# A change to a kernel

A Trainium2 kernel in raw Bass. Each change is traced through the code before it is run; then its result is given, and at the end why.

## The inputs

From the reference program:

~~~python
D_MODEL = 1024
BATCH = 1
SEQ = 256
DEPTH = 1
CHUNK = 64
D_CONV = D_MODEL
CONV_WIDTH = 31
D_SGU = D_MODEL
SGU_BLOCK = 128
SGU_GROUPS = 8
SGU_GROUP_DIM = D_SGU // SGU_GROUPS
D_IN = 2 * D_CONV + 2 * D_SGU + 2 * D_MODEL
SPLITS = (D_CONV, 2 * D_CONV, 2 * D_CONV + 2 * D_SGU, 2 * D_CONV + 2 * D_SGU + D_MODEL)
N_EXPERTS = 32
TOP_K = 4
D_EXPERT = D_MODEL
SWIGLU_LIMIT = 7.0
SWIGLU_ALPHA = 1.702
MOE_BLOCK = 128
LN_EPS = 1e-5
DEEPNORM_ALPHA = float((2 * DEPTH) ** 0.25)
DEEPNORM_BETA = float((8 * DEPTH) ** -0.25)
DEPTH_2 = 2
N_MIXERS = 2
N_POOL_LAYERS = (DEPTH_2 + 1) // 2
N_GDN_LAYERS = DEPTH_2 // 2
PLE_DIM = 256
D_FF = 4 * D_MODEL
POOL_WINDOWS = (2, 4, 8, 16)
N_POOL_GROUPS = len(POOL_WINDOWS)
POOL_GROUP = D_MODEL // N_POOL_GROUPS
GDN_HEADS = 8
GDN_HEAD_DIM = 128
GDN_KEY_DIM = GDN_HEADS * GDN_HEAD_DIM
GDN_VAL_DIM = GDN_HEADS * GDN_HEAD_DIM
GDN_CONV_DIM = 2 * GDN_KEY_DIM + GDN_VAL_DIM
CONV_WIDTH_2 = 4
RMS_EPS = 1e-6
L2_EPS = 1e-6
def setup_inputs(seed=0):
    out = dict(first_inputs(seed))
    for name, value in second_inputs(seed + 1).items():
        if name != "x":
            out[name + "_2"] = value
    return out
def setup_inputs(seed=0):
    import zlib
    import numpy as np
    out = dict(_drawn_inputs(seed))
    spreads = {}
    factors = {'b_mod': 4.473,
     'b_in': 8.0,
     'conv_b': 8.0,
     'ln_a_g': 8.0,
     'ln_a_b': 33.121,
     'b_a': 23.851,
     'ln_v_g': 8.0,
     'ln_v_b': 38.342,
     'b_s': 7.676,
     'b_b': 25.721,
     'b_out': 8.0,
     'b_router': 22.125,
     'b_gu': 8.0,
     'b_dn': 8.0,
     'post2_b': 3.048,
     'pool_b_2': 4.198,
     'gdn_norm_w_2': 25.824,
     'ple_gate_b_2': 8.0}
    for name, (base, spread) in spreads.items():
        noise = np.random.default_rng([zlib.crc32(name.encode()), seed]).standard_normal(out[name].shape)
        drawn = base * np.exp(spread * noise) if base else spread * noise
        out[name] = __import__('jax').numpy.asarray(drawn.astype(out[name].dtype))
    for name, factor in factors.items():
        out[name] = (out[name] * factor).astype(out[name].dtype)
    return out
~~~

## The kernel

This version passes the check below. Parts that the changes do not touch are left out, as marked.

~~~python
from contextlib import ExitStack
import concourse.bass as bass
from concourse import mybir
F32 = mybir.dt.float32
F32R = mybir.dt.float32r
BF16 = mybir.dt.bfloat16
I32 = mybir.dt.int32
ALU = mybir.AluOpType
ACT = mybir.ActivationFunctionType
AX = mybir.AxisListType
P = 128
BANKS = 8
BANK = 512
# ... lines 14 to 29 left out
def build(nc, A, out):
    S, D = A["x"].shape[1], A["x"].shape[2]
# ... lines 32 to 36 left out
    NE = A["w_router"].shape[2]
# ... lines 38 to 50 left out
    with ctx:
# ... lines 52 to 58 left out
        area_base = -(-nc.sbuf_base // 32) * 32
        area = sb("area", [P, 11 * 2048])
        area_r = nc.alloc_sbuf_tensor_at("area_r", [P, 11 * 2048], F32R, offset=area_base)
        apad = sb("apad", [P, ND, PADC + S])
        norm_bc = sb("norm_bc", [P, 2 * D])
        gain_bc, bias_bc = norm_bc[:, 0:D], norm_bc[:, D:2 * D]
        g2_bc = sb("g2_bc", [P, D])
        cols = sb("cols", [P, BANK])
        ident = sb("ident", [P, P])
        ones = sb("ones", [P, P])
        minus_half = sb("minus_half", [P, 8])
        before = sb("before", [P, P])
        upto = sb("upto", [P, P])
        chunk_ones = sb("chunk_ones", [P, P])
        decay_mask = sb("decay_mask", [P, P])
        level = sb("level", [P, 6, P])
        slot_row = sb("slot_row", [P, NBLK, 2, BLK])
        slot_int = g2_bc[:, 0:NBLK * 2 * BLK].bitcast(I32)
        inv_pos = sb("inv_pos", [P, 16])
        expert_hot = sb("expert_hot", [96, NE + 1], BF16)
        expert_sel = sb("expert_sel", [96, BLK], BF16)
        cond = sb("cond", [P, ND, 32])
        modc = sb("modc", [P, 48])
        sc1p = sb("sc1p", [P, ND])
        sc2p = sb("sc2p", [P, ND])
        stats = sb("stats", [P, NT, NH, 6])
        mv = sb("mv", [P, NT, 2])
        rstd = sb("rstd", [P, NT])
        w_router = sb("w_router_sb", [P, ND, NE])
        router_bc = sb("router_bc", [P, NE])
        rt = sb("rt", [P, 10, NT, NE])
        top8 = sb("top8", [P, NT, 8])
        rsum = sb("rsum", [P, NT])
        counts = sb("counts", [1, NE], I32)
        gateT = sb("gateT", [NE, S])
        place = sb("place", [P, NT, NE + 3])
        gate_of = sb("gate_of", [P, NT, NE])
        sm = sb("sm", [P, 16, NT, HEADS])
        alog_bc = sb("alog_bc", [P, HEADS])
        dt_bc = sb("dt_bc", [P, HEADS])
        normw_bc = sb("normw_bc", [P, P])
        w_ba = rt[:, 0:2, :, :].rearrange("p i t (k n) -> p (i t k) n", n=2 * HEADS)
        banks = [ctx.enter_context(nc.psum_tensor(f"bank{i}", [P, BANK], F32)) for i in range(BANKS)]
        def a(i, w=1):
            return area[:, i * 2048:(i + w) * 2048]
        def feat(i):
            return a(i).rearrange("p (m t) -> p m t", t=S)
        def tok(i):
            return a(i).rearrange("p (t d) -> p t d", d=D)
        def half(i, j):
            return area[:, i * 2048 + j * 1024:i * 2048 + (j + 1) * 1024].rearrange("p (h d) -> p h d", d=P)
        def feat_r(i):
            return area_r[:, i * 2048:(i + 1) * 2048].rearrange("p (m t) -> p m t", t=S)
        def tok_r(i):
            return area_r[:, i * 2048:(i + 1) * 2048].rearrange("p (t d) -> p t d", d=D)
        x_tok = tok(0)
        X_HIGH, X_LOW = 1, 9
        HID = 2
        HID_HIGH = (10, 7, 8, X_HIGH)
        def unit(w, kq, c):
            return w[UK * P * kq:UK * P * (kq + 1), BANK * c:BANK * (c + 1)].rearrange("(k p) n -> p k n", p=P)
        def fours(w, cs):
            return [unit(w, kq, c) for c0 in cs for kq in range(2) for c in range(c0, c0 + 4)]
        def slabs(w, cs):
            return [unit(w, kq, c) for c in cs for kq in range(w.shape[0] // (UK * P))]
        w_mod, w_in = A["w_mod"][0], A["w_in"][0]
        gdn_in, gdn_out = A["gdn_w_in_2"][0], A["gdn_w_out_2"][0]
        C = D // BANK
        stream = []
        def add(name, units):
            stream.extend((name, u) for u in units)
        mod2_halves = fours(w_mod, (4, 8))
        def add_slab(name, w, c):
            add(name, slabs(w, (c,)))
# ... lines 133 to 141 stand in the diff
        add_slab("v_1", w_in, 3 * C + 1)
        add_mod2(1)
        add_mod2(2)
        add_slab("u_0", w_in, 2 * C)
        add_mod2(3)
        add_slab("u_1", w_in, 2 * C + 1)
        add_slab("g_a_0", w_in, 4 * C)
        add_slab("g_a_1", w_in, 4 * C + 1)
        add_slab("g_b_0", w_in, 5 * C)
        add_slab("g_b_1", w_in, 5 * C + 1)
        add("w_b", slabs(A["w_b"][0], range(C)))
        add("w_a", slabs(A["w_a"][0], range(C)))
        add("w_out", slabs(A["w_out"][0], range(C)))
        PRE = len(stream)
        for i in range(2):
            if i == 1:
                add("qkv", slabs(gdn_in, range(0, 3 * C)))
                add("z", slabs(gdn_in, range(3 * C, 4 * C)))
                add("gdn_out", slabs(gdn_out, range(C)))
            add(f"gate{i}", slabs(A["ple_gate_w_2"][i], range(C)))
            add(f"w1_{i}", slabs(A["mlp_w1_2"][i], range(DFF // BANK)))
            add(f"w2_{i}", [unit(A["mlp_w2_2"][i], kq, c) for kq in range(DFF // (UK * P)) for c in range(C)])
        first_unit = {}
        for n, (name, _) in enumerate(stream):
            first_unit.setdefault(name, n)
        DN_ORDER = (0, 2, 1, 3)
        NGU, NU = ND, ND + len(DN_ORDER)
        GU_SLOTS = tuple(range(NGU))
        DN_SLOTS = ((8, 9, 10, 11), (12, 13, 14, 15))
        slot_area = [ring[:, u, :, :].rearrange("p k n -> p (k n)") for u in range(RING)] + \
                    [a(9), a(10), a(5), a(8), a(1), a(4), a(6), a(7), norm_bc[:, :]]
        ER = NU + len(DN_SLOTS[1])
        PRE_SLOTS = dict(mod1=tuple(range(8)), a_gate_0=(8, 9), a_gate_1=(0, 1), a_val_0=(2, 3), a_val_1=(0, 1),
                         v_0=(2, 3), v_1=(0, 1), u_0=(2, 3), u_1=(0, 1), g_a_0=(2, 3), g_a_1=(0, 1),
                         g_b_0=(2, 3), g_b_1=(0, 1), w_b=(2, 3, 0, 1), w_a=(4, 5, 6, 7), w_out=(8, 9, 10, 11),
# ... lines 177 to 183 stand in the diff
            for i in range(len(PRE_SLOTS[name])):
                used_at[first_unit[name] + i] = len(used_at) + 1
        for name in PRE_PARTS:
            for i in range(2):
                split_at[first_unit[name] + i] = len(split_at)
        split_unit_of = {i: n for n, i in split_at.items()}
        def pair_slots(i):
            return RING2 + 2 * (i % SPLITS), RING2 + 2 * (i % SPLITS) + 1
        pre_slot, pre_landed, pre_loads, held = {}, {}, [0] * len(slot_area), {}
        slot_freed, pair_freed = {}, {}
        for n in range(PRE):
            slot = PRE_SLOTS[stream[n][0]][n - first_unit[stream[n][0]]]
            pre_slot[n] = slot
            slot_freed[n] = held.get(slot)
            pre_loads[slot] += 1
            pre_landed[n] = 16 * pre_loads[slot]
            if n in split_at:
                i = split_at[n]
                held[slot] = ("split", i + 1)
                pair_freed[i] = [held[x] for x in pair_slots(i) if x in held]
                for x in pair_slots(i):
                    held[x] = ("used", used_at[n])
            else:
                held[slot] = ("used", used_at[n])
        def expert_slot(j, u):
            return GU_SLOTS[u] if u < NGU else DN_SLOTS[j][u - NGU]
        def expert_landed(g, j, u):
            earlier = pre_loads[expert_slot(j, u)]
            if u < NGU:
                return g * (16 * EG) + 16 * (earlier + j + 1)
            return g * 16 + 16 * (earlier + 1)
        load_order = [(0, u) for u in range(NGU)] + [(0, u) for u in range(NGU, NU)]
        for e in range(1, NE):
            load_order += [(e, u) for u in range(NGU, NU)] + [(e, u) for u in range(NGU)]
        LATE = {name: n - PRE for name, n in first_unit.items() if n >= PRE}
        def slot_of(n):
            return pre_slot[n] if n < PRE else (n - PRE) % RING2
        def landed_count(n):
            if n < PRE:
                return pre_landed[n]
            return 16 * (pre_loads[slot_of(n)] + NE + (n - PRE) // RING2 + 1)
        def unit_high(i):
            return ring_r[:, RING2 + 2 * (i % SPLITS), :, :]
        def unit_low(i):
            return ring_r[:, RING2 + 2 * (i % SPLITS) + 1, :, :]
        assert RING2 + 2 * SPLITS == RING
        def split_unit(eng, i, part):
            raw = ring[:, i % RING2, :, :]
            if part == "high":
                eng.wait_ge(w_full[i % RING2], landed_count(PRE + i))
                eng.wait_ge(w_used, PRE + NU * NE + max(i - SPLITS + 1, 0))
                nc.scalar.activation(unit_high(i), raw, ACT.Copy).then_inc(w_high, 1)
            else:
                eng.wait_ge(w_high, i + 1)
                nc.vector.tensor_tensor(unit_low(i), raw, unit_high(i), ALU.subtract).then_inc(w_split, 1)
        def split_early(eng, i, part):
            n = split_unit_of[i]
            raw = ring[:, slot_of(n), :, :]
            if part == "high":
                eng.wait_ge(w_full[slot_of(n)], landed_count(n))
                for kind, count in pair_freed[i]:
                    eng.wait_ge(w_used if kind == "used" else early_split, count)
                nc.scalar.activation(unit_high(i), raw, ACT.Copy).then_inc(early_high, 1)
            else:
                eng.wait_ge(early_high, i + 1)
                nc.vector.tensor_tensor(unit_low(i), raw, unit_high(i), ALU.subtract).then_inc(early_split, 1)
        class EarlySplitter:
            def __init__(self, eng, part):
                self.eng, self.part, self.next = eng, part, 0
            def below(self, end):
                for i in range(self.next, end):
                    split_early(self.eng, i, self.part)
                self.next = max(self.next, end)
        class Splitter:
            def __init__(self, eng, part):
                self.eng, self.part, self.next = eng, part, 0
            def below(self, end):
                for i in range(self.next, min(end, len(stream) - PRE)):
                    split_unit(self.eng, i, self.part)
                self.next = max(self.next, end)
        first_group, total = {}, [0]
        def group(name, n, align=None):
            while align is not None and total[0] % BANKS != align:
# ... lines 267 to 274 stand in the diff
        group("moe", 4, align=0)
        group("pooled", 4)
        group("pool_tok", 4)
        for i in range(2):
            if i == 1:
                group("x4T", 4)
                for s in range(6):
                    group(f"qkv{s}", 2)
                    if s:
                        group(f"qkvT{s - 1}", 2)
                group("z0", 2)
                group("ba", 1)
                group("qkvT5", 2)
                def ahead(n, *names):
                    for name, k in (("g_col", 1), ("g_row", 2), ("kT", 2), ("qT", 2), ("kbT", 2), ("AT", 2),
                                    ("qkT", 2), ("oT", 2)):
                        if name in names:
                            group(f"{name}.{n}", k)
                ahead(0, "kT", "qT")
                group("z1", 2)
                ahead(0, "g_col", "g_row", "kbT", "AT", "qkT")
                beside = {2: ("g_col", "g_row", "kT"), 3: ("qT", "kbT"), 4: ("AT",), 5: ("qkT",)}
                for n in range(NT):
                    group(f"X1.{n}", 2)
                    for s in range(1, 6):
                        group(f"T{s}.{n}", 2)
                        group(f"XX{s}.{n}", 4 if s < 5 else 2)
                        if n == 0 and s in beside:
                            ahead(1, *beside[s])
                        if n == 1 and s == 4:
                            ahead(0, "oT")
                    group(f"u.{n}", 2)
                    group(f"wT.{n}", 2)
                    for c in range(2):
                        if 2 * n + c > 0:
                            group(f"wS.{n}.{c}", 2)
                        if 2 * n + c < 3:
                            group(f"S.{n}.{c}", 2)
                        group(f"o.{n}.{c}", 2)
                group("gdn_out", 4)
                ahead(1, "oT")
            group(f"xT_{i}", 4)
            group(f"pT_{i}", 1)
            group(f"gate_{i}", 4)
            group(f"proj_{i}", 4)
            group(f"w1_{i}", 2 * DFF // BANK)
            group(f"w2_{i}", 4)
        def G(name, i=0):
            return first_group[name] + i
        def bank(g):
            return banks[g % BANKS]
        used, at = {}, [0] * BANKS
        order = []
        for name, g0 in first_group.items():
            order.append((name, g0))
        names = [n for n, _ in order]
        sizes = {}
# ... lines 332 to 338 stand in the diff
                used[g] = at[g % BANKS]
        bank_full = [sem(f"bank_full{i}") for i in range(BANKS)]
        bank_free = [sem(f"bank_free{i}") for i in range(BANKS)]
        def claim(pe, g):
            if used[g] > 1:
                pe.wait_ge(bank_free[g % BANKS], used[g] - 1)
        def full(eng, g):
            eng.wait_ge(bank_full[g % BANKS], used[g])
        def emptied(eng, g):
            eng.wait_ge(bank_free[g % BANKS], used[g])
        def fills(ins, g):
            ins.then_inc(bank_full[g % BANKS], 1)
        def empties(ins, g):
            ins.then_inc(bank_free[g % BANKS], 1)
        w_full = [sem(f"w_full{u}") for u in range(len(slot_area))]
        early_high, early_split = sem("early_high"), sem("early_split")
        h_high, h_low = sem("h_high"), sem("h_low")
        w_used = sem("w_used")
        w_high, w_split = sem("w_high"), sem("w_split")
        x_high = sem("x_high")
        alpha_done = sem("alpha_done")
        hid_high = sem("hid_high")
        root_asked, root_given = sem("root_asked"), sem("root_given")
        x_in = sem("x_in")
        packs_in = sem("packs_in")
        ws_in = sem("ws_in")
        rows_in = sem("rows_in")
        bc_in = sem("bc_in")
        bc_used = sem("bc_used")
        b_out_in = sem("b_out_in")
        b_s_in = sem("b_s_in")
        g1_ready = sem("g1_ready")
        late_in = sem("late_in")
        consts = sem("consts")
        pool_step = sem("pool_step")
        dve_step = sem("dve_step")
        act_step = sem("act_step")
        conv_step = sem("conv_step")
        mix_biased = sem("mix_biased")
        cond_ready = sem("cond_ready")
        wsT_ready = sem("wsT_ready")
        mod1_ready = sem("mod1_ready")
        hid_ready = sem("hid_ready")
        mod2_ready = sem("mod2_ready")
        xn_ready = sem("xn_ready")
        conv_ready = sem("conv_ready")
        v_ready = sem("v_ready")
        m_ready = sem("m_ready")
        route_ready = sem("route_ready")
        bgu_ready = sem("bgu_ready")
        areas_free = sem("areas_free")
        moe_pe, moe_dve, moe_act = sem("moe_pe"), sem("moe_dve"), sem("moe_act")
        diag_ready = sem("diag_ready")
        scaled = sem("scaled")
        alpha_x = sem("alpha_x")
        gate_biased = sem("gate_biased")
        ffn_in = sem("ffn_in")
        windows_ready = sem("windows_ready")
        x_ready = sem("x_ready")
        cpad_ready = sem("cpad_ready")
        silu_ready = sem("silu_ready")
        conv4_ready = sem("conv4_ready")
        gdn_dve = sem("gdn_dve")
        gdn_act = sem("gdn_act")
        u_ready = sem("u_ready")
        next_ready, g_row_exp = sem("next_ready"), sem("g_row_exp")
        pe_mark = sem("pe_mark")
        out_done = sem("out_done")
        COL, c0 = {}, 0
        for name, n in (("c", ND), ("b_mod", 48), ("b_in", 48), ("conv_b", ND), ("ln_a_g", ND), ("ln_a_b", ND),
                        ("b_a", ND), ("b_b", ND), ("b_out", ND),
                        ("gdn_conv", 3 * ND * GTAPS), ("conv_w", TAPS * ND)):
            COL[name] = c0
            c0 += n
        assert c0 <= BANK
# ... lines 414 to 416 left out
        ws_raw, wsT = half(9, 0), half(9, 1)
        mod_row = area[:, 9 * 2048:9 * 2048 + 1024].rearrange("p (r n) -> p r n", n=BANK)
        row8 = area[0:1, 10 * 2048:10 * 2048 + D]
        def col(name, i):
            return cols[:, COL[name] + i:COL[name] + i + 1]
# ... lines 422 to 495 left out
        def experts(eng, steps, overflow, last_block):
            head = {eng.engine: 0} if steps is PE else None
# ... lines 498 to 507 left out
        FIRST = [b for b in range(BANKS // 2, BANKS) if b != G("gateT") % BANKS][:2]
# ... lines 509 to 555 left out
        def _(pool):
# ... lines 557 to 620 left out
            pool.wait_ge(w_used, used_at[first_unit["mod2_3"] + 3])
# ... lines 622 to 625 left out
            for e in range(4):
                emptied(pool, G("convT", e))
                emptied(pool, G("mix", e))
# ... lines 629 to 685 left out
        def _(pe):
# ... lines 687 to 704 left out
            def feature_major(name, gname, xT, n_slab, first=0, unit0=0):
                n0 = first_unit[name] + unit0
# ... lines 707 to 721 left out
            def token_major(name, gname, lhs, n_slab, bias=None, first=0):
                n0 = first_unit[name]
                for s in range(n_slab):
                    u = [unit_ready(n0 + 2 * s), unit_ready(n0 + 2 * s + 1)]
                    for t in range(NT):
                        g = G(gname, NT * (first + s) + t)
                        claim(pe, g)
                        if bias is not None:
                            mm(bank(g)[:, :], ones[0:1, :], bias[0:1, BANK * (first + s):BANK * (first + s + 1)],
                               start=True, stop=False)
                        for k in range(ND):
                            ins = mm(bank(g)[:, :], lhs(k, t), u[k // UK][:, k % UK, :],
                                     start=k == 0 and bias is None, stop=k == ND - 1)
# ... lines 735 to 754 left out
            def feature_major_early(name, gname, xs, gi, x_half=lambda h: None):
                feature_major_parts(lambda h: early_unit(split_at[first_unit[name] + h]), gname, xs, gi, x_half)
# ... lines 757 to 759 left out
                    x_half(h)
                    u = unit_parts(h)
                    for q in range(2):
                        if h == 0:
                            claim(pe, gs[q])
                        for m in range(2):
                            c = (2 * q + m) * P
                            for k in range(UK):
                                ins = three(bank(gs[q])[:, m * S:(m + 1) * S],
                                            parts_of(u, k, slice(c, c + P)),
                                            parts_of(xs, UK * h + k, slice(None)),
                                            h == 0 and m == 0 and k == 0, h == 1 and m == 1 and k == UK - 1)
                        if h == 1:
                            fills(ins, gs[q])
                    if h == 0:
                        ins.then_inc(w_used, 1)
                    else:
                        owed[0] = True
            def token_major_late(name, gname, lhs, n_slab, bias=None):
                for s in range(n_slab):
                    for h in range(2):
                        u = late_unit(LATE[name] + 2 * s + h)
                        for t in range(NT):
                            g = G(gname, NT * s + t)
                            if h == 0:
                                claim(pe, g)
                                if bias is not None:
                                    mm(bank(g)[:, :], ones[0:1, :], bias[0:1, BANK * s:BANK * (s + 1)],
                                       start=True, stop=False)
                            for k in range(UK):
                                ins = three(bank(g)[:, :], lhs(UK * h + k, t),
                                            parts_of(u, k, slice(None)),
                                            h == 0 and k == 0 and bias is None, h == 1 and k == UK - 1)
                            if h == 1:
                                fills(ins, g)
                        if h == 0:
                            ins.then_inc(w_used, 1)
                    owed[0] = True
            xs = (feat_r(X_HIGH), feat_r(X_LOW))
            def x_parts(k, t):
                return parts_of(xs, k, slice(t * P, (t + 1) * P))
            def tokens_of(xT):
                return lambda k, t: xT[:, k, t * P:(t + 1) * P]
            def to_features(gname, src, ready, done):
                for t in range(NT):
                    pe.wait_ge(ready, done + t + 1)
                    for q in range(4):
                        g = G(gname, q)
                        if t == 0:
                            claim(pe, g)
                        for m in range(2):
                            ins = mm(bank(g)[:, m * S + t * P:m * S + (t + 1) * P],
                                     src[:, t, (2 * q + m) * P:(2 * q + m + 1) * P], ident[:, :],
                                     is_transpose=True, start=True, stop=True)
                            settle(ins)
                        if t == NT - 1:
                            fills(ins, g)
            def to_tokens(gname, src, wait=None):
                for hf in range(NH):
                    for t in range(NT):
                        if wait:
                            wait(hf)
                        transposed(G(gname, NT * hf + t),
                                   [(src[:, 4 * hf + m, t * P:(t + 1) * P], m * P) for m in range(4)])
            pe.wait_ge(consts, 1)
            pe.wait_ge(packs_in, 16 * 12)
            g = G("cols")
            claim(pe, g)
            c = 0
            for i, r in enumerate(PACK_ROWS):
                ins = mm(bank(g)[:, c:c + r], packs[0:r, i, :], ident[0:r, 0:r], is_transpose=True,
                         start=True, stop=True)
                c += r
            fills(ins, g)
            pe.wait_ge(ws_in, 16)
# ... lines 835 to 841 stand in the diff
                for k in range(UK):
                    for j in range(4):
                        ins = mm(bank(g)[32 * j:32 * j + 32, :], cond[:, UK * kq + k, :], u[j][:, k, :],
                                 start=kq == 0 and k == 0, stop=kq == 1 and k == UK - 1)
                        settle(ins)
                        if k == UK - 1 and not (kq == 1 and j == 3):
                            ins.then_inc(w_used, 1)
                if kq == 1:
                    fills(ins, g)
# ... lines 851 to 871 stand in the diff
            token_major("v_0", "v", tokens_of(hT), 1, bias=row8)
            mod2_part(2)
            token_major("v_1", "v", tokens_of(hT), 1, bias=row8, first=1)
            mod2_part(3)
            feature_major_early("u_0", "u", h_parts, 0)
            feature_major_early("u_1", "u", h_parts, 2)
            modulation_rows("mod2", 2)
            feature_major_early("g_a_0", "g_a", h_parts, 0)
            feature_major_early("g_a_1", "g_a", h_parts, 2)
            feature_major_early("g_b_0", "g_b", h_parts, 0)
            pe.wait_ge(v_ready, NT)
            pe.wait_ge(wsT_ready, 1)
            vt = tok(4)
            for q in range(4):
                g = G("mix", q)
                claim(pe, g)
                for m in range(2):
                    gr = 2 * q + m
                    for t in range(NT):
                        ins = mm(bank(g)[:, m * S + t * P:m * S + (t + 1) * P],
                                 vt[:, t, gr * P:(gr + 1) * P], wsT[:, gr, :], start=True, stop=True)
                        settle(ins)
                fills(ins, g)
            feature_major("g_b_1", "g_b", hT, 1, first=1)
            for q in range(4):
                emptied(pe, G("mix", q))
            feature_major("w_b", "w_b", feat(5), 1)
            pe.wait_ge(conv_ready, 1)
            to_tokens("convT", feat(3))
            feature_major("w_b", "w_b", feat(5), 1, first=1, unit0=2)
            to_features("yaT", tok(8), xn_ready, NT)
            for q in range(4):
                emptied(pe, G("yaT", q))
            feature_major("w_a", "w_a", feat(2), C)
            pe.wait_ge(diag_ready, 1)
            for q in range(4):
                g = G("gates_bc", q)
                claim(pe, g)
                for i in range(4):
                    ins = mm(bank(g)[:, i * P:(i + 1) * P], ones[:, :], gate_diag[:, 4 * q + i, :],
                             start=True, stop=True)
                    settle(ins)
                fills(ins, g)
            pe.wait_ge(m_ready, 4)
            token_major("w_out", "w_out", tokens_of(feat(6)), C)
            to_features("h2T", tok(3), xn_ready, 2 * NT)
            h2T = feat(1)
            pe.wait_ge(rows_in, 48)
            g = G("router")
            claim(pe, g)
            for t in range(NT):
                for k in range(ND):
                    if t == 0 and k % 2 == 0:
                        emptied(pe, G("h2T", k // 2))
                    ins = mm(bank(g)[:, t * NE:(t + 1) * NE], h2T[:, k, t * P:(t + 1) * P], w_router[:, k, :],
                             start=k == 0, stop=k == ND - 1)
            fills(ins, g)
            to_tokens("h2_tok", h2T)
            pe.wait_ge(route_ready, 2)
            g = G("pos")
            claim(pe, g)
            sel = R["sel"]
            mm(bank(g)[:, 0:NE], before[:, :], sel[:, 0, :], start=True, stop=True)
            mm(bank(g)[:, NE:2 * NE], before[:, :], sel[:, 1, :], start=True, stop=False)
            mm(bank(g)[:, NE:2 * NE], ones[:, :], sel[:, 0, :], start=False, stop=True)
            mm(bank(g)[0:1, 2 * NE:3 * NE], ones[:, 0:1], sel[:, 0, :], start=True, stop=False)
            ins = mm(bank(g)[0:1, 2 * NE:3 * NE], ones[:, 0:1], sel[:, 1, :], start=False, stop=True)
            fills(ins, g)
            pe.wait_ge(route_ready, 3)
            transposed(G("gateT"), [(gate_of[:, t, 0:NE], t * P) for t in range(NT)])
            for q in range(4):
                emptied(pe, G("h2_tok", q))
            emptied(pe, G("pos"))
            bX, bG, bU, bT = banks[4], banks[5], banks[6], banks[7]
            def step(ins):
# ... lines 947 to 1024 left out
            emptied(pe, G("gateT"))
            pe.wait_ge(route_ready, 4)
            pe.wait_ge(bgu_ready, 1)
            for i in range(4):
                t, hf = i // NH, i % NH
                ins = mm(banks[i][:, :], gateT[:, t * P:(t + 1) * P], b_dn_sb[:, hf * BANK:(hf + 1) * BANK],
# ... lines 1031 to 1323 left out
            for n_unit in range(SPLITS):
                out_part(n_unit, 0)
            o_transposed(1, lambda q: dve_step_ready())
            for q in range(2):
                emptied(pe, G("oT.1", q))
                out_part(q, 1)
            out_part(2, 1)
            out_part(3, 0)
            out_part(3, 1)
            ffn(1)
        @block.scalar
        def _(act):
            f = nc.scalar.activation
            n = [0]
            def link(ins):
                n[0] += 1
                ins.then_inc(act_step, 1)
                act.wait_ge(act_step, n[0])
            def load(dst, src, s):
                act.dma_start(dst, src).then_inc(s, 16)
            load(x_tok, A["x"][0].rearrange("(t p) d -> p t d", p=P), x_in)
            r = 0
            for v in (A["c"][0], A["b_mod"][0], A["b_in"][0], A["conv_b"][0], A["ln_a_g"][0], A["ln_a_b"][0]):
                k = v.shape[0] // P
                load(packs[r:r + k, 0, :], rows(v), packs_in)
                r += k
            r = 0
            for v in (A["b_a"][0], A["b_b"][0], A["b_out"][0]):
                load(packs[r:r + ND, 1, :], rows(v), packs_in)
                r += ND
            load(packs[0:96, 2, :], A["gdn_conv_2"][0].rearrange("j (m n) -> (j m) n", n=P), packs_in)
            cw = A["conv_w"][0].rearrange("j (m n) -> (j m) n", n=P)
            load(packs[0:P, 3, :], cw[0:P, :], packs_in)
            load(packs[0:PACK_ROWS[4], 4, :], cw[P:TAPS * ND, :], packs_in)
            load(ws_raw, A["w_s"][0].rearrange("g i j -> i g j"), ws_in)
            load(w_router[:, :, :], A["w_router"][0].rearrange("(k p) e -> p k e", p=P), rows_in)
            load(router_bc[:, :], A["b_router"][0:1, :].to_broadcast([P, NE]), rows_in)
            emptied(act, G("cols"))
            f(cond[:, :, :], cols[:, COL["c"]:COL["c"] + ND].unsqueeze(2).to_broadcast([P, ND, 32]), ACT.Silu)\
                .then_inc(cond_ready, 1)
            load(row8, A["b_in"][0:1, 3 * D:4 * D], rows_in)
            load(b_s_bc.rearrange("p g i -> p (g i)"),
                 A["b_s"][0].rearrange("(o g) i -> o (g i)", o=1).to_broadcast([P, D]), b_s_in)
            early = EarlySplitter(act, "high")
            g = G("mod1")
            full(act, g)
            empties(f(mod_row[:, 0, :], bank(g)[:, :], ACT.Copy), g)
            early.below(1)
            def pairs(gname, fn, qs=range(4)):
                for q in qs:
                    g = G(gname, q)
                    full(act, g)
                    for m in range(2):
                        ins = fn(2 * q + m, bank(g)[:, m * S:(m + 1) * S])
                    empties(ins, g)
            act.wait_ge(mod1_ready, 1)
            for q in range(4):
                g = G("hT", q)
                full(act, g)
                for m in (2 * q, 2 * q + 1):
                    ins = f(feat_r(1)[:, m, :], bank(g)[:, m % 2 * S:(m % 2 + 1) * S], ACT.Identity,
                            bias=modc[:, m:m + 1], scale=sc1p[:, m:m + 1])
                ins.then_inc(h_high, 1)
            early.below(4)
            def gate_a(m, ps):
                return f(feat(3)[:, m, :], ps, ACT.Sigmoid, bias=col("b_in", ND + m))
            def gelu_u(m, ps):
                return f(feat(5)[:, m, :], ps, ACT.Gelu, bias=col("b_in", 2 * ND + m))
            def sigmoid_a(m, ps):
                return f(feat(6)[:, m, :], ps, ACT.Sigmoid, bias=col("b_in", 4 * ND + m))
            def sigmoid_b(m, ps):
                return f(feat(7)[:, m, :], ps, ACT.Sigmoid, bias=col("b_in", 5 * ND + m))
            def gelu_v(s):
                for t in range(NT):
                    g = G("v", NT * s + t)
# ... lines 1399 to 1405 stand in the diff
            pairs("a_gate", gate_a, (0, 1))
            early.below(7)
            pairs("a_gate", gate_a, (2, 3))
            early.below(8)
            modulation_row(0)
            gelu_v(0)
            early.below(10)
            gelu_v(1)
            modulation_row(1)
            early.below(13)
            pairs("u", gelu_u, (0, 1))
            early.below(15)
            pairs("u", gelu_u, (2, 3))
            early.below(17)
            pairs("g_a", sigmoid_a, (0, 1))
            early.below(18)
            pairs("g_a", sigmoid_a, (2, 3))
            pairs("g_b", sigmoid_b)
            for hf in range(NH):
                for t in range(NT):
                    g = G("convT", NT * hf + t)
                    full(act, g)
                    empties(f(tok(8)[:, t, hf * BANK:(hf + 1) * BANK], bank(g)[:, :], ACT.Copy), g)
            pairs("yaT", lambda m, ps: f(feat(2)[:, m, :], ps, ACT.Silu, bias=col("ln_a_b", m),
                                         scale=col("ln_a_g", m)))
            for q in range(4):
                g = G("gates_bc", q)
                full(act, g)
                if q < 2:
                    for i in range(4):
                        emptied(act, G("yaT", i))
                    empties(f(g1_bc[:, q * BANK:(q + 1) * BANK], bank(g)[:, :], ACT.Copy), g)
                else:
                    empties(f(g2_bc[:, (q - 2) * BANK:(q - 1) * BANK], bank(g)[:, :], ACT.Copy), g)
            act.wait_ge(mod2_ready, 1)
            act.wait_ge(bgu_ready, 1)
            pairs("h2T", lambda m, ps: f(feat(1)[:, m, :], ps, ACT.Identity, bias=modc[:, 24 + m:25 + m],
                                         scale=sc2p[:, m:m + 1]), (0, 2))
            f(cond[:, 0, 0:1], minus_half[:, 0:1], ACT.Exp)
            act.wait_ge(route_ready, 1)
            for t in range(NT):
                ins = f(R["ex"][:, t, :], R["tmp"][:, t, :], ACT.Exp)
            ins.then_inc(moe_act, 1)
            for hf in range(NH):
                for t in range(NT):
                    g = G("h2_tok", NT * hf + t)
                    full(act, g)
                    empties(f(h2_tok[:, t, hf * BANK:(hf + 1) * BANK], bank(g)[:, :], ACT.Copy), g)
            def act_block(w, st, y):
                DV.did(act, w, "gate_min")
                f(g_sig, g_min, ACT.Sigmoid, scale=SWIGLU).then_inc(moe_act, 1)
                if isinstance(w[2], int) and w[1] == EG - 1:
                    f(xg[0], xg_staged, ACT.Copy).then_inc(moe_act, 1)
                PE.did(act, w, "spread_T")
                f(st, banks[4][:, 0:S], ACT.Copy).then_inc(moe_act, 1)
                if isinstance(w[2], int):
                    act.wait_ge(w_used, w[0] * (EG * NU) + (PRE + (w[1] + 1) * NU))
                else:
                    PE.did(act, w, "down")
                f(y, banks[7][:, :], ACT.Copy).then_inc(moe_act, 1)
            f(bgu_parts, bgu_split, ACT.Copy).then_inc(moe_act, 1)
            act.wait_ge(moe_pe, 2)
            f(xg[1], banks[FIRST[1]][:, :].rearrange("p (d s) -> p d s", s=2 * BLK), ACT.Copy).then_inc(moe_act, 1)
            act.wait_ge(route_ready, 4)
            experts(act, AC, lambda w: act_block(w, spread_T, y_blk), lambda w: act_block(w, spread_T, y_blk))
            def load_ffn(i):
                for dst, src in ((tok(7), A["ple_proj_2"][i].rearrange("(k p) n -> p k n", p=P)),
                                 (area[:, 8 * 2048:8 * 2048 + 512].rearrange("p (t c) -> p t c", t=NT),
                                  A["p_2"][i, 0].rearrange("(t p) c -> p t c", p=P)),
                                 (gate_b_bc, A["ple_gate_b_2"][i:i + 1, :].to_broadcast([P, D]))):
                    load(dst, src, ffn_in)
            late = Splitter(act, "high")
            late.below(2)
            for q in range(4):
                g = G("pooled", q)
# ... lines 1481 to 1645 left out
        def _(dve):
# ... lines 1647 to 1699 left out
            g = G("cols")
            full(dve, g)
            empties(v.tensor_copy(cols[:, 0:c0], bank(g)[:, 0:c0]), g)
            for q in range(2):
                g = G("wsT", q)
                full(dve, g)
                empties(v.tensor_copy(wsT[:, 4 * q:4 * q + 4, :],
                                      bank(g)[:, :].rearrange("p (h d) -> p h d", d=P)), g)
                emptied(dve, g)
            v.memset(wsT[KCH:P, :, 0:KCH], 0.0).then_inc(wsT_ready, 1)
# ... lines 1710 to 1712 left out
            emptied(dve, G("cols"))
            def mod_columns(g, r):
                full(dve, g)
                c = slice(16 * r, 16 * r + 16)
                empties(v.tensor_tensor(modc[:, c].rearrange("p (j i) -> p j i", i=4),
                                        bank(g)[:, :].rearrange("p (i j r) -> p j i r", i=4, r=32)[:, :, :, 0],
                                        cols[:, COL["b_mod"]:COL["b_mod"] + 48][:, c]
                                        .rearrange("p (j i) -> p j i", i=4), ALU.add), g)
                emptied(dve, g)
            mod_columns(G("mod1T"), 0)
# ... lines 1723 to 1726 left out
            for q in range(4):
                g = G("hT", q)
# ... lines 1729 to 1741 left out
            for q in range(4):
                emptied(dve, G("a_gate", q))
            acc = feat(3)
            def value_half(c):
                for q in (2 * c, 2 * c + 1):
                    g = G("a_val", q)
# ... lines 1748 to 1766 left out
            def mixed(q):
                g = G("mix", q)
# ... lines 1769 to 1778 left out
            for h in range(2 * TAPS):
# ... lines 1780 to 1786 left out
                if h == 44:
                    for r in range(2):
                        mod_columns(G("mod2T", r), 1 + r)
# ... lines 1790 to 1805 left out
            def weigh(nm, i, q):
                emptied(dve, G("g_b" if nm == "w_b" else "g_a", q))
# ... lines 1808 to 1998 left out
            g = G("gateT")
            full(dve, g)
            empties(v.tensor_copy(gateT[:, :], bank(g)[0:NE, 0:S]), g)
# ... lines 2002 to 2435 left out
~~~

## The check

Each version is built for the chip and then run in the instruction-level simulator with its race detector on. The run must end, and the outputs must be finite and agree with the reference within bounds. A version can fail by a data race, a semaphore race, a deadlock, NaN or inf, wrong values, a read of memory that it has not written, or a refusal by the build. The simulator fills memory that was never written with NaN and refuses most reads of bytes that still belong to an earlier tile.

## Change 1, to the kernel above

~~~diff
--- before.py
+++ after.py
@@ -133,9 +133,9 @@
         def add_mod2(i):
             add(f"mod2_{i}", mod2_halves[4 * i:4 * i + 4])
         add("mod1", fours(w_mod, (0,)))
+        add_mod2(0)
         add_slab("a_gate_0", w_in, C)
         add_slab("a_gate_1", w_in, C + 1)
-        add_mod2(0)
         add_slab("a_val_0", w_in, 0)
         add_slab("a_val_1", w_in, 1)
         add_slab("v_0", w_in, 3 * C)
@@ -177,7 +177,7 @@
                          mod2_0=(12, 16, 17, 18), mod2_1=(12, 16, 17, 18), mod2_2=(12, 16, 17, 18),
                          mod2_3=(12, 16, 17, 18))
         PRE_PARTS = ("a_gate_0", "a_gate_1", "a_val_0", "a_val_1", "u_0", "u_1", "g_a_0", "g_a_1", "g_b_0")
-        PE_ORDER = ("mod1", "a_gate_0", "a_gate_1", "a_val_0", "mod2_0", "a_val_1", "mod2_1", "v_0", "mod2_2", "v_1",
+        PE_ORDER = ("mod1", "mod2_0", "a_gate_0", "a_gate_1", "a_val_0", "a_val_1", "mod2_1", "v_0", "mod2_2", "v_1",
                     "mod2_3", "u_0", "u_1", "g_a_0", "g_a_1", "g_b_0", "g_b_1", "w_b", "w_a", "w_out")
         used_at, split_at = {}, {}
         for name in PE_ORDER:
@@ -267,8 +267,10 @@
                 total[0] += 1
             first_group[name] = total[0]
             total[0] += n
-        for name, n in (("cols", 1), ("wsT", 2), ("mod1", 1), ("mod1T", 1), ("hT", 4), ("a_gate", 4), ("a_val", 4),
-                        ("mod2", 2), ("v", 4), ("u", 4), ("mod2T", 2), ("g_a", 4), ("g_b", 4), ("mix", 4),
+        for name, n in (("cols", 1), ("wsT", 2), ("mod1", 1), ("mod1T", 1), ("hT", 4), ("mod2_row0", 1), ("a_gate", 4)):
+            group(name, n)
+        group("a_val", 4, align=first_group["a_gate"] % BANKS)
+        for name, n in (("mod2_row1", 1), ("v", 4), ("u", 4), ("mod2T", 2), ("g_a", 4), ("g_b", 4), ("mix", 4),
                         ("w_b", 4), ("convT", 4), ("yaT", 4), ("w_a", 4), ("gates_bc", 4), ("w_out", 4), ("h2T", 4),
                         ("router", 1), ("h2_tok", 4), ("pos", 1), ("gateT", 1)):
             group(name, n)
@@ -332,7 +334,7 @@
         for j, (name, g0) in enumerate(order):
             nxt = order[j + 1][1] if j + 1 < len(order) else total[0]
             sizes[name] = nxt - g0
-        sizes["gateT"] = 1
+        sizes["gateT"], sizes["a_gate"] = 1, 4
         for name in names:
             for g in range(first_group[name], first_group[name] + sizes[name]):
                 at[g % BANKS] += 1
@@ -835,7 +837,7 @@
             for q in range(2):
                 transposed(G("wsT", q), [(ws_raw[:, 4 * q + i, :], i * P) for i in range(4)])
             def modulation_half(name, n0, r, kq):
-                g = G(name, r)
+                g = G(name) if r is None else G(f"{name}_row{r}")
                 if kq == 0:
                     claim(pe, g)
                 u = [unit_ready(n0 + j) for j in range(4)]
@@ -851,21 +853,21 @@
                     owed[0] = True
             def modulation_rows(name, rounds):
                 for r in range(rounds):
-                    emptied(pe, G(name, r))
+                    emptied(pe, G(name) if name == "mod1" else G(f"{name}_row{r}"))
                     transposed(G(name + "T", r), [(mod_row[:, r, i * P:(i + 1) * P], i * P) for i in range(4)])
             pe.wait_ge(cond_ready, 1)
-            modulation_half("mod1", first_unit["mod1"], 0, 0)
+            modulation_half("mod1", first_unit["mod1"], None, 0)
             to_features("hT", tok(2), xn_ready, 0)
-            modulation_half("mod1", first_unit["mod1"] + 4, 0, 1)
+            modulation_half("mod1", first_unit["mod1"] + 4, None, 1)
             modulation_rows("mod1", 1)
             hT = feat(8)
             h_parts = (feat_r(1), feat_r(2))
             def mod2_part(i):
                 modulation_half("mod2", first_unit[f"mod2_{i}"], i // 2, i % 2)
+            mod2_part(0)
             feature_major_early("a_gate_0", "a_gate", h_parts, 0, lambda h: pe.wait_ge(h_low, 2 + 2 * h))
             feature_major_early("a_gate_1", "a_gate", h_parts, 2)
             feature_major_early("a_val_0", "a_val", h_parts, 0)
-            mod2_part(0)
             feature_major_early("a_val_1", "a_val", h_parts, 2)
             mod2_part(1)
             pe.wait_ge(rows_in, 48)
@@ -1399,7 +1401,7 @@
                     full(act, g)
                     empties(f(tok(4)[:, t, s * BANK:(s + 1) * BANK], bank(g)[:, :], ACT.Gelu), g)
             def modulation_row(r):
-                g = G("mod2", r)
+                g = G(f"mod2_row{r}")
                 full(act, g)
                 empties(f(mod_row[:, r, :], bank(g)[:, :], ACT.Copy), g)
             early.below(5)
~~~

### Trace

1. The diff, hunk by hunk.
 - Stream: `add_mod2(0)` moves ahead of `a_gate_0`. Touches load order, `w_full`, slots 12, 16, 17, 18.
 - `PE_ORDER`: `mod2_0` now follows `mod1`; touches every `used_at` after it, up to `a_val_1`.
 - Groups: `mod2` is split into `mod2_row0` and `mod2_row1`, and `a_val` is aligned to the banks of `a_gate`.
 - `sizes["a_gate"] = 4`: bank use counts.
 - `modulation_half`, `modulation_rows`, `modulation_row`: new group names.
 - PE program: `mod2_part(0)` moves before `a_gate_0`.

2. Group numbers. Before: `a_gate` 9-12, `a_val` 13-16, `mod2` 17-18, `v` 19-22, `gateT` 75. After: `cols` 0, `wsT` 1-2, `mod1` 3, `mod1T` 4, `hT` 5-8, `mod2_row0` 9 (bank 1), `a_gate` 10-13 (banks 2-5). The alignment target is 10 % 8 = 2, so the total is padded from 14 to 18. Then `a_val` 18-21 (banks 2-5), `mod2_row1` 22 (bank 6), `v` 23-26 (7, 0, 1, 2), `u` 27-30 (3-6), `mod2T` 31-32 (7, 0), `g_a` 33-36 (1-4), `g_b` 37-40. Everything from `v` to `gateT` moves by exactly four; `gateT` is 79, bank 7, and `moe` is aligned to 80 both before and after.

3. Does the padding spoil the counts? `sizes` for `a_gate` would come out 8 (10 to 18), counting banks 6, 7, 0, 1 without any fill. The line `sizes["gateT"], sizes["a_gate"] = 1, 4` restores 4. `gateT` now has no gap after it, so 1 is right there too.

4. Bank 1 holds the open accumulation of row 0 from `mod2_part(0)` until `mod2_part(1)`. Does anything write bank 1 in between? PE runs `a_gate` and `a_val` there, banks 2-5 only. The next user of bank 1 is `v` group 25, in `v_1`; its `claim` waits for the empty by `modulation_row(0)`, which ACT executes before `gelu_v(0)`. The Trainium skill says a `first_mm` clears bits over the bank's written quadrants; the four `j` products sit at partitions 32j, so they do not clear one another. No foreign write reaches the open group.

5. Row 1: bank 6, group 22. Its earlier user is `hT` 6. Its next is `u` 30 in `u_1`; ACT empties row 1 in `modulation_row(1)` before `early.below(13)`. `modulation_rows("mod2", 2)` waits on `mod2_row0` and `mod2_row1` by the new names.

6. The aligned `a_val` now waits for `a_gate` to be emptied. Does this close a cycle with the splitter? New `used_at`: `mod1` 1-8, `mod2_0` 9-12, `a_gate_0` 13-14, `a_gate_1` 15-16, `a_val_0` 17-18, `a_val_1` 19-20. The slot lists fit RING = 10 with three pairs (4,5), (6,7), (8,9), inferred because the defining lines are left out.
 - Unit 4: pair (6,7), count 14, in ACT's `early.below(5)`. The second unit of `a_gate_0` leaves `owed`, settled by `a_gate_1`, whose units 2 and 3 were split in `early.below(4)`.
 - ACT then empties `a_gate` 0 and 1, so `a_val_0` can claim banks 2 and 3.
 - `early.below(7)`: unit 5 waits for 15, unit 6 for 16. The 16 comes from the first product of `a_val_0`, which needs unit 4 and bank 2, both given by then.
 - ACT empties `a_gate` 2 and 3, needing only `a_gate_1`; `a_val_1` claims banks 4 and 5 after that. `early.below(8)`: unit 7 waits for 17, given by the first half of `a_val_0`.
 No edge points back, on the ACT side. DVE's low-half calls sit on left-out lines, but each low split waits only for `early_high`.

7. Later claims on `a_val` banks, emptied by DVE: before, `v_1` needed `a_val` 0 and 1, and `u_0` needed 2 and 3. Now `v_1` needs 0, `u_0` needs 1 and 2, `u_1` needs 3. Each demand comes no earlier than before, so DVE's unseen order is not asked for more.

8. `w_used` around the moved block. `mod1`'s second half gives three increments and sets `owed[0] = True`. The following `transposed` or, failing that, `settle(ins)` on the first product of `mod2_part(0)` pays it. Because `kq` is 0, all four `mod2_0` units increment at k = UK - 1 and leave nothing owed. `a_val_0` to `a_val_1` is now the same chain as `a_gate_0` to `a_gate_1`. The order agrees with the new `PE_ORDER`.

9. Loads. `mod2_1` stays after `v_1` in the stream. `v_0` needs splits 5 and 6, `v_1` splits 7 and 8; none needs `mod2_1` consumed. `mod2_1` needs counts up to 12, now met earlier. No load cycle.

10. The moved load itself. `slot_freed` for `mod2_0` is `None` before and after. Before, if the loads share one queue, they stood behind `a_gate_1`, whose slots 0 and 1 wait for `mod1` to be used; now nothing holds them. With RING = 10 the slots are `a(5)`, `a(6)`, `a(7)`, `norm_bc`. Are those bytes used at the start? The printed early users are `x_tok` a(0), `tok(2)`, `feat_r(1)`, `feat_r(2)`, `feat(8)`, `ws_raw`, `wsT` and `mod_row` in a(9), `row8` in a(10). None overlaps. `gelu_u` writes a(5) and `sigmoid_a` a(6) much later. Where `packs` lies is left out. ACT issues `row8` and `b_s_bc` only after `emptied(act, G("cols"))`, which would suit `packs` lying beside them, but that wait also serves `cond`. This point stays open.

11. The shift by four at the MoE. `FIRST` takes two of banks 4-7 except the bank of `gateT`: before, bank 3 gave [4, 5]; now bank 7 gives [4, 5] again. Those banks were last used by `h2_tok` 76 and 77, and PE waits for all four `h2_tok`. `router` is in bank 1, which `b_dn` overwrites; PE has waited for `route_ready` by then. `bT` is bank 7, still read by DVE as `gateT`; `emptied(pe, G("gateT"))` precedes the `b_dn` products, and `FIRST` keeps the earlier staging off it. The lines between are left out.

12. `mod2T` (7, 0) meets `g_b` 2 and 3 next, in `g_b_1`, exactly the pairing before the change; DVE's `mod_columns` at h = 44 has the same partner. `mix` still reuses `g_a`'s banks.

13. Weighing: the counts, the claims and the splitter chain all close. The riskiest new access is the unguarded early load of `mod2_0` into slots 12, 16, 17, 18; the printed early tiles (`tok(2)`, `feat(8)`, a(9), a(10)) miss those areas, with only the placement of `packs` unseen. A race there would be the failure if one exists; a pass is forecast.

Verdict before the run: it passes the check (chance of passing: 74 in 100).

### Result

The version passed the check. It also gave the right result on a Trainium2 chip.

## Why change 1 passed

A near version deadlocked:

~~~text
DeadlockException: Deadlock detected!
simulate(): machine quiescent with 54 timeline(s) still parked — deadlock:
  core 0 I-103: parked on SemWait { wait: SyncWait { sync_type: semaphore, id: 139, ant_name: Some("w_used"), wait_mode: sem_ge_imm, wait_value: Some(24), wait_reg: None }, receive_overhead_ns: 0 }
  core 0 I-1211: parked on SemWait { wait: SyncWait { sync_type: semaphore, id: 139, ant_name: Some("w_used"), wait_mode: sem_ge_imm, wait_value: Some(36), wait_reg: None }, receive_overhead_ns: 8 }
[cut]
~~~

From that version to this one:

~~~diff
--- before.py
+++ after.py
@@ -335,5 +335,5 @@
             nxt = order[j + 1][1] if j + 1 < len(order) else total[0]
             sizes[name] = nxt - g0
-        sizes["gateT"] = 1
+        sizes["gateT"], sizes["a_gate"] = 1, 4
         for name in names:
             for g in range(first_group[name], first_group[name] + sizes[name]):
~~~

The riskiest place is the gap that `align` opens in the group numbering. `a_gate` takes groups 10-13, and `a_val` is pushed to 18. The loop computes `sizes[name] = nxt - g0`, which would give `a_gate` 8 groups and count 14-17 on banks 6, 7, 0 and 1, where no instruction fills or empties anything. `sizes["gateT"], sizes["a_gate"] = 1, 4` removes those uses.

The near version lacks it. PE then likely parks first in `v_0`, at the `claim` of group 23 on bank 7. `used[23]` is 3 instead of 2 (`hT` 7, phantom 15, `v` 23), so the claim waits for `bank_free` 2, while only `hT` ever empties that bank.

The message fits. `mod2_1` owns `w_used` counts 21-24, and its last increment is left as `owed[0] = True`, which later PE work pays. With PE parked, the count would stay at 23, and a wait for 24 never ends. The wait for 36 matches `pool.wait_ge(w_used, used_at[first_unit["mod2_3"] + 3])`. The part of the message shown has no bank wait and the rest is cut, so the parked claim is recounted from the code, not read from the message.

The rule comes from the code: each counted use of a bank must have one real fill and one real empty.

The trace in hindsight. Step 3 decided it: size 8, banks 6, 7, 0, 1, and the line that restores 4. The group numbers of step 2, the counts of steps 6 to 9 and the bank pairings of steps 11 and 12 recount correctly.

Step 13 is false in "with only the placement of `packs` unseen": the placement of `b_s_bc`, also loaded early, is not printed either.

Step 6 inferred RING = 10, and steps 6, 8, 10 and 11 rested partly on left-out lines. The pass settles, for the simulator, step 10's open doubt about the early `mod2_0` load meeting `packs`; the correct chip result does not by itself exclude a race.

To carry over. When a change aligns a group to a bank by skipping numbers, check that per-bank use counts derived from the distance to the next group exclude the skipped numbers, since a counted use that nothing empties blocks the next claim of that bank.
